# A change to a kernel

A Trainium2 kernel in Tile for eight cores. Each change is traced through the code before it is run; then its result is given, and at the end why.

## The inputs

From the reference program:

~~~python
D_MODEL = 1024
BATCH = 1
SEQ = 512
DEPTH = 1
CHUNK = 64
RET_HEADS = 8
RET_QK_DIM = 64
RET_V_DIM = 128
DSA_HEADS = 8
DSA_HEAD_DIM = 64
DSA_KV_LATENT = 128
IDX_HEADS = 8
IDX_DIM = 64
IDX_TOPK = 256
Q_BLOCK = 128
N_BUCKETS = 32
MAX_DISTANCE = 128
N_GROUPS = 4
EXPERTS_PER_GROUP = 4
N_EXPERTS = N_GROUPS * EXPERTS_PER_GROUP
EXPERT_FF = 256
EXPERT_TOPK = 2
MOE_BLOCK = 4096
ROPE_BASE = 10000.0
NORM_EPS = 1e-6
GN_EPS = 1e-5
IN_SPLITS = (RET_HEADS * RET_QK_DIM, RET_HEADS * RET_QK_DIM, RET_HEADS * RET_V_DIM, RET_HEADS * RET_V_DIM,
             DSA_HEADS * DSA_HEAD_DIM, DSA_KV_LATENT, IDX_HEADS * IDX_DIM, IDX_DIM, IDX_HEADS)
D_IN = sum(IN_SPLITS)
kernel_name = "chunk_causal_retention_dsa_hmoe_block"
_drawn_inputs = setup_float32
def setup_float32(seed: int = 0) -> dict:
    key = jax.random.key(0)
    ks = jax.random.split(key, 24)
    f = jnp.float32
    L, D = DEPTH, D_MODEL
    RV = RET_HEADS * RET_V_DIM
    DV = DSA_HEADS * DSA_HEAD_DIM
    def nrm(k, shape, scale):
        return jax.random.normal(k, shape, f) * scale
    def gain(k, shape):
        return 1.0 + 0.05 * jax.random.normal(k, shape, f)
    return {
        "x": nrm(ks[0], (BATCH, SEQ, D), 1.0),
        "c": nrm(ks[1], (BATCH, D), 1.0),
        "w_ada": nrm(ks[2], (L, D, 6 * D), 0.5 * D ** -0.5),
        "b_ada": nrm(ks[3], (L, 6 * D), 0.01),
        "norm_mix_g": gain(ks[4], (L, D)),
        "w_in": nrm(ks[5], (L, D, D_IN), D ** -0.5),
        "ret_gn_g": gain(ks[6], (L, RV)),
        "dsa_kv_norm_g": gain(ks[7], (L, DSA_KV_LATENT)),
        "w_dsa_kv_up": nrm(ks[8], (L, DSA_KV_LATENT, 2 * DSA_HEAD_DIM), DSA_KV_LATENT ** -0.5),
        "rel_bias": nrm(ks[9], (N_BUCKETS, DSA_HEADS), 0.5),
        "w_ret_out": nrm(ks[10], (L, RV, D), RV ** -0.5),
        "w_dsa_out": nrm(ks[11], (L, DV, D), DV ** -0.5),
        "w_gate": nrm(ks[12], (L, D, 2 * D), D ** -0.5),
        "b_gate": nrm(ks[13], (L, 2 * D), 0.01),
        "w_o": nrm(ks[14], (L, D, D), D ** -0.5),
        "norm_ffn_g": gain(ks[15], (L, D)),
        "w_group_router": nrm(ks[16], (L, D, N_GROUPS), D ** -0.5),
        "b_group_router": nrm(ks[17], (L, N_GROUPS), 0.01),
        "w_expert_router": nrm(ks[18], (L, D, N_EXPERTS), D ** -0.5),
        "b_expert_router": nrm(ks[19], (L, N_EXPERTS), 0.01),
        "w_exp_gate": nrm(ks[20], (L, N_EXPERTS, D, EXPERT_FF), D ** -0.5),
        "w_exp_up": nrm(ks[21], (L, N_EXPERTS, D, EXPERT_FF), D ** -0.5),
        "w_exp_down": nrm(ks[22], (L, N_EXPERTS, EXPERT_FF, D), EXPERT_FF ** -0.5),
        "norm_final_g": gain(ks[23], (D,)),
    }
def setup_float32(seed=0):
    import zlib
    import numpy as np
    out = dict(_drawn_inputs(seed))
    spreads = {}
    factors = {'b_ada': 4.94,
     'norm_mix_g': 3.725,
     'ret_gn_g': 8.0,
     'dsa_kv_norm_g': 8.0,
     'rel_bias': 4.734,
     'b_gate': 8.0,
     'norm_ffn_g': 3.402,
     'b_group_router': 8.0,
     'b_expert_router': 35.953}
    for name, (base, spread) in spreads.items():
        noise = np.random.default_rng([zlib.crc32(name.encode()), seed]).standard_normal(out[name].shape)
        drawn = base * np.exp(spread * noise) if base else spread * noise
        out[name] = __import__('jax').numpy.asarray(drawn.astype(out[name].dtype))
    for name, factor in factors.items():
        out[name] = (out[name] * factor).astype(out[name].dtype)
    return out
def setup_inputs():
    return {k: jnp.asarray(v).astype(jnp.bfloat16) for k, v in setup_float32(0).items()}
~~~

## The kernel

This version passes the check below. Parts that the changes do not touch are left out, as marked.

~~~python
import math
import ml_dtypes
import numpy as np
import concourse.bass as bass
from concourse import mybir
AF = mybir.ActivationFunctionType
ALU = mybir.AluOpType
AX = mybir.AxisListType
BF = mybir.dt.bfloat16
F16 = mybir.dt.float16
F32 = mybir.dt.float32
I16 = mybir.dt.int16
ALL = [list(range(8))]
RING = ("core_a", "core_b", "hbm")
NEG = -30000.0
NBIAS = 584
ROUNDS = 4
LEVELS = 5 ** ROUNDS
def input_shard_spec():
    return {
        "c": (None, RING),
        "w_ada": (None, RING, None),
        "w_gate": (None, None, RING),
        "b_gate": (None, RING),
        "ret_gn_g": (None, RING),
        "w_exp_gate": (None, RING, None, None),
        "w_exp_up": (None, RING, None, None),
        "w_exp_down": (None, RING, None, None),
    }
def _rel_bucket(rel):
    n = np.abs(rel)
    nf = np.maximum(n, 1).astype(np.float32)
    large = 8 + (np.log(nf / np.float32(8)) / np.float32(math.log(128 / 8)) * np.float32(8)).astype(np.int32)
    large = np.minimum(large, 15)
    return (rel > 0).astype(np.int32) * 16 + np.where(n < 8, n, large)
def _tables():
# ... lines 37 to 39 left out
    E = np.zeros((128, 4, 128))
# ... lines 41 to 43 left out
    for par in range(2):
# ... lines 45 to 56 left out
    for par in range(2):
# ... lines 58 to 74 left out
    t["cos"] = np.tile(np.cos(ang), (4, 1))
    t["sin"] = np.tile(np.sin(ang), (4, 1))
# ... lines 77 to 85 left out
    t["iota"] = np.tile(np.arange(8), (128, 1))
# ... lines 87 to 116 left out
SHARE = dict(
    rl="C8", wa2="C8", w2="C8", ys="D8", wvgg="D8", wa1="G4", hfg="I4", wA="E20", wo="E20", wdo="B8",
    P="G4", hid="G4", sl="H4", PT="I4", hb="I4", sd="H4",
    hf="f2a", u32="f2a", mixa="f2a", hgf="f2b", xn="f2b", mixb="f2b", junk="f2c", vf="f2c", vm="f2d", xoT="f2g", Ef="f2e", gb="f2e",
)
def kernel(tc, ins, outs):
    nc = tc.nc
    V, S, G, T, SP = nc.vector, nc.scalar, nc.gpsimd, nc.tensor, nc.sync
# ... lines 125 to 132 left out
    scr = nc.dram_tensor("bias_scr", [8, NBIAS], BF)
# ... lines 134 to 136 left out
    wada = ins["w_ada"].rearrange("l p d -> (l p) d")
    win = ins["w_in"].rearrange("l (k p) d -> p (l k) d", p=128)
    from contextlib import ExitStack
    with ExitStack() as es:
        sb = es.enter_context(tc.sbuf_pool(name="sb", bufs=1))
        pp = es.enter_context(tc.psum_pool(name="pp", bufs=4))
        def st(shape, dt, name):
            return sb.tile(shape, dt, name=name, tag=SHARE.get(name, name))
        def ps(shape, name, dt=F32, tag="ps"):
            return pp.tile(shape, dt, name=name, tag=tag)
        m1 = st([128, 16], F32, "m1"); m1g = st([128, 8, 16], F32, "m1g")
        m2 = st([128, 32], F32, "m2"); m2g = st([128, 8, 32], F32, "m2g")
        ikx = st([128, 64], F32, "ikx"); ikg = st([128, 8, 64], F32, "ikg")
        lax = st([128, 64], F16, "lax"); lag = st([128, 8, 64], F16, "lag")
        uo = st([128, 2, 8, 64], F16, "uo"); uG = st([128, 8, 8, 64], F16, "uG")
        rt_s = st([128, 8, 64], F16, "rt_s"); rt_r = st([128, 8, 64], F16, "rt_r")
        gt_s = st([128, 8, 2, 64], F16, "gt_s"); gt_r = st([128, 8, 2, 64], F16, "gt_r")
        u2 = [st([128, 4, 64], BF, f"u2{i}") for i in range(2)]; ug = [st([128, 8, 4, 64], BF, f"ug{i}") for i in range(2)]
        gT = st([16, 64], F16, "gT"); gTg = st([16, 8, 64], F16, "gTg")
        yr = [st([128, 8, 4, 64], BF, f"yr{i}") for i in range(2)]
        os_ = st([64, 1024], BF, "os_"); og = nc.dram_tensor("og_dram", [64, 8, 1024], BF)
        cc = es.enter_context(tc.collective(
            replica_groups=ALL,
            shared_outs=[t[:] for t in (m1g, m2g, ikg, lag, uG, rt_r, gt_r, ug[0], ug[1], gTg, yr[0], yr[1])] + [og[:, :, :]],
            sems=13))
        sems = list(cc.sems)
        def gather(dst, src, i):
            inc = cc.remote_dma_broadcast_einops(dst, src, remote_sem=sems[i], repeat="R p f -> S p R f")
            cc.wait_inc(sems[i], inc, acquire=[dst])
        def a2a(dst, src, i):
            inc = cc.remote_dma_broadcast_einops(dst, src, remote_sem=sems[i], rearrange="R p S f -> S p R f")
            cc.wait_inc(sems[i], inc, acquire=[dst])
        def gate(ap):
            G.memset(ap, 0.0)
        es.enter_context(tc.manual_schedule())
        identb = st([128, 128], BF, "identb")
# ... lines 173 to 184 left out
        for a, b in ((0, 768), (768, 1408), (1408, 2048)):
            SP.dma_start(wa1[:, a:b], wada[:, a:b])
        pid = SP.partition_id()
        xo = st([64, 1024], BF, "xo")
        SP.dma_start(xo[:], x2.rearrange("(j c i) d -> c j i d", j=8, c=8)[bass.ds(pid, 1)].rearrange("o j i d -> (o j) i d"))
        wA = st([128, 8, 1224], BF, "wA")
        wdq, wdkv, wiq, wik, wiw = wA[:, :, 0:512], wA[:, :, 512:640], wA[:, :, 640:1152], wA[:, :, 1152:1216], wA[:, :, 1216:1224]
        for k in range(8):
            SP.dma_start(wA[:, k, 512:], win[:, k, 3584:4296])
        Ef = st([64, 512], F32, "Ef")
        SP.dma_start(Ef[:], ef_d[:, :])
        blob = st([128, blob_np.shape[1]], F16, "blob")
# ... lines 197 to 199 left out
        def C(nm_):
            a, n = cols[nm_]
            return blob[:, a:a + n]
# ... lines 203 to 205 left out
        SP.dma_start(relb[:], ins["rel_bias"][:, :])
        hot = st([32, NBIAS], BF, "hot")
        SP.dma_start(hot[:], hot_d[bass.ds(pid, 1)].rearrange("o b m -> b (o m)"))
        wkv = st([128, 128], BF, "wkv")
        SP.dma_start(wkv[:], ins["w_dsa_kv_up"].rearrange("l p d -> p (l d)"))
        wqk = st([128, 8, 2, 64], BF, "wqk")
        for s in range(2):
            SP.dma_start(wqk[:, :, s], win[:, :, s * 512:(s + 1) * 512].rearrange("p k (c d) -> p k c d", c=8)[:, :, bass.ds(pid, 1), :].rearrange("p k o d -> p k (o d)"))
        iqbd = st([128, 4, 2, 4, 16], F32, "iqbd")
        dqbd = st([128, 4, 2, 4, 16], F16, "dqbd")
        wsel = st([128, 4, 4, 2, 16], F32, "wsel")
        mhalf = st([128, 8], F32, "mhalf")
        V.memset(mhalf[:], -0.5)
        V.memset(iqbd[:], 0.0)
        V.memset(dqbd[:], 0.0)
        V.memset(wsel[:], 0.0)
        onesf = st([128, 128], F32, "onesf")
        V.memset(onesf[:], 1.0)
        lo = st([128, 1], F32, "lo")
        V.memset(lo[:], 0.0)
        wps = ps([128, 256], "wps", tag="lg")
        def heat(n):
            for _ in range(n):
                T.matmul(wps[:], warm[:, 0:128], warm[:], start=True, stop=True)
        heat(5)
        cps = ps([128, 1], "cps")
        T.matmul(cps[:], crow[:], oneb[:], start=True, stop=True)
        heat(4)
        cth = st([128, 1], F32, "cth"); scT = st([128, 2], F16, "scT"); scF = st([128, 1], F32, "scF"); cT = st([128, 1], F32, "cT")
        S.activation(cth[:], cps[:], AF.Tanh, scale=0.5)
        V.tensor_scalar(cT[:], cps[:], 0.5, None, op0=ALU.mult)
        V.scalar_tensor_tensor(scF[:], cth[:], 1.0, cT[:], op0=ALU.add, op1=ALU.mult)
        V.tensor_copy(scT[:, 0:1], scF[:])
        V.tensor_tensor(scT[:, 1:2], scF[:], scT[:, 0:1], op=ALU.subtract)
        mps = ps([128, 16, 2], "mps")
        for m in range(16):
            T.matmul(mps[:, m], wa1[:, m * 128:(m + 1) * 128], scT[:], start=True, stop=True)
        V.tensor_reduce(m1[:], mps[:], axis=AX.X, op=ALU.add)
        gather(m1g[:], m1[:], 0)
        junk = st([128, 1024], BF, "junk")
        ss = st([64, 3], F32, "ss"); msx = st([64, 1], F32, "msx"); rstd = st([64, 1], F32, "rstd")
        S.activation(junk[0:64, 0:512], xo[:, 0:512], AF.Square, accum_out=ss[:, 0:1])
        V.scalar_tensor_tensor(junk[0:64, 512:], xo[:, 512:], 1.0, xo[:, 512:], op0=ALU.mult, op1=ALU.mult, accum_out=ss[:, 1:2])
        G.tensor_tensor(ss[:, 2:3], ss[:, 0:1], ss[:, 1:2], op=ALU.add)
# ... lines 250 to 265 left out
        vT = st([128, 96], F32, "vT")
        V.tensor_copy(vT[:], vps[:])
        ident = st([128, 128], F16, "ident")
# ... lines 269 to 294 left out
        for a in range(2):
            for k in range(8):
                T.matmul(ikp[:], wikw[:, k].rearrange("p a b -> p (a b)"), uo[:, a, k], start=(a == 0 and k == 0), stop=(a == 1 and k == 7))
        S.copy(ikx[:], ikp[:])
        gather(ikg[:], ikx[:], 1)
        gather(uG[:].rearrange("p r k q -> p r (k q)"), uo[:, 0].rearrange("p k q -> p (k q)"), 2)
        gate(blob[0:1, nc2:nc2 + 2])
        def loadw(dst, src, nk, wid):
            for k in range(0, nk, 2):
                SP.dma_start(dst[:, k, 0:704], src[:, k, 0:704])
                SP.dma_start(dst[:, k + 1, 0:704], src[:, k + 1, 0:704])
                SP.dma_start(dst[:, k:k + 2, 704:wid], src[:, k:k + 2, 704:wid])
        wvgg = st([128, 8, 4, 128], BF, "wvgg")
        wvg = wvgg[:, :, 0:2]
        wg = wvgg[:, :, 2:4].rearrange("p k a b -> p k (a b)")
        SP.dma_start(blob[:, nc2:nc3], blob_d[:, nc2:nc3])
        for s in (1, 0):
            SP.dma_start(wvg[:, :, s], win[:, :, 1024 + s * 1024:2048 + s * 1024].rearrange("p k (c d) -> p k c d", c=8)[:, :, bass.ds(pid, 1), :].rearrange("p k o d -> p k (o d)"))
            if s:
                SP.dma_start(blob[:, nc3:], blob_d[:, nc3:])
        for k in range(0, 8, 2):
            SP.dma_start(wA[:, k:k + 2, 0:512], win[:, k:k + 2, 3072:3584])
        dec = st([128, 512], F16, "dec")
        SP.dma_start(dec[:], dec_d[bass.ds(pid, 1)].rearrange("o p f -> p (o f)"))
        for a, b in ((0, 3), (3, 6), (6, 8)):
            SP.dma_start(wg[:, a:b], ins["w_gate"].rearrange("l (k p) d -> p (l k) d", p=128)[:, a:b])
        ikf = ikg[:].rearrange("p c (j i) -> p j c i", j=8)
        iwp = ps([64, 8], "iwp")
        for a in range(2):
            for k in range(8):
                T.matmul(iwp[:], uo[:, a, k], wiw[:, k], start=(a == 0 and k == 0), stop=(a == 1 and k == 7))
        iw = st([64, 8], F32, "iw")
        V.tensor_copy(iw[:], iwp[:])
        qp = ps([128, 4, 4, 16], "iqp")
        for m in range(4):
            for a in range(2):
                for k in range(8):
                    T.matmul(qp[:, m].rearrange("p a b -> p (a b)"), wiq[:, k, m * 128:(m + 1) * 128], uo[:, a, k], start=(a == 0 and k == 0), stop=(a == 1 and k == 7))
            if m % 2:
                for par in range(2):
                    pr = slice(par * 64, par * 64 + 64)
                    S.copy(iqbd[pr, :, par, m - 1:m + 1], qp[pr, m - 1:m + 1].rearrange("p m t q -> p t m q"))
        wx = ps([128, 4, 8], "wx")
        for t in range(1, 4):
            T.matmul(wx[:, t], Ef[:, t * 128:(t + 1) * 128], iw[:], start=True, stop=True)
        kvp = ps([64, 128], "kvp")
        for k in range(8):
            T.matmul(kvp[:], uo[:, 0, k], wdkv[:, k], start=(k == 0), stop=(k == 7))
        kss = st([64, 1], F32, "kss"); kms = st([64, 1], F32, "kms"); krs = st([64, 1], F32, "krs"); jk2 = st([64, 128], BF, "jk2")
        S.activation(jk2[:], kvp[:], AF.Square, accum_out=kss[:])
        G.tensor_scalar(kms[:], kss[:], 1.0 / 128, 1e-6, op0=ALU.mult, op1=ALU.add)
        G.tensor_tensor(krs[:], kms[:], mhalf[0:64, 0:1], op=ALU.pow)
        lat = st([64, 128], F16, "lat")
        wxm = st([128, 3, 8], F32, "wxm")
        V.tensor_tensor(wxm[:], wx[:, 1:4], C("hm").unsqueeze(1).to_broadcast([128, 3, 8]), op=ALU.mult)
        wcol = st([128, 3], F32, "wcol")
# ... lines 351 to 355 left out
        def spm(t):
            W = 128 * (t + 1)
            sp_ = ps([128, W], f"sp{t}", tag="lg")
            T.matmul(sp_[:], iqbd[:, t].rearrange("p a b c -> p (a b c)"), ikf[:, 0:2 * (t + 1)], start=True, stop=True)
            if t % 2:
                S.activation(rl[:, t, :W], sp_[:], AF.Relu)
            else:
                V.tensor_scalar(rl[:, t, :W], sp_[:], 0.0, None, op0=ALU.max)
        def scm(t):
            W = 128 * (t + 1)
            T.matmul(scp[:, :W], wsel[:, t].rearrange("p a b c -> p (a b c)"), rl[:, t, :W], start=(t == 3), stop=(t == 1))
        spm(3)
        spm(2)
        S.activation(lat[:], kvp[:], AF.Copy, scale=krs[:])
        scm(3)
        spm(1)
        scm(2)
        ltp = ps([128, 64], "ltp", F16)
        T.transpose(ltp[:], lat[:], ident[0:64, 0:64])
        S.activation(lax[:], ltp[:], AF.Copy, scale=vT[:, 83:84])
        gather(lag[:], lax[:], 3)
        scm(1)
        mn = st([128, 1], F32, "mn"); mx = st([128, 1], F32, "mx"); rng = st([128, 1], F32, "rng"); rsc = st([128, 1], F32, "rsc")
        V.tensor_reduce(mn[:], scp[:], axis=AX.X, op=ALU.min)
        V.tensor_reduce(mx[:], scp[:], axis=AX.X, op=ALU.max)
        V.tensor_tensor(rng[:], mx[:], mn[:], op=ALU.subtract)
# ... lines 382 to 418 left out
        V.tensor_scalar(chi[:, 0:1], chi[:, 0:1], 7.0, None, op0=ALU.min)
        V.scalar_tensor_tensor(j8[:], C("iota"), chi[:, 0:1], t8[:], op0=ALU.is_equal, op1=ALU.mult, accum_out=th[:])
        msk = st([128, 512], F16, "msk")
        V.tensor_scalar(msk[:], vf[:], th[:], NEG, op0=ALU.is_lt, op1=ALU.mult)
        E = C("Em")
        def uk(k):
            return uG[:, :, k]
        bgh = st([128, 2], F32, "bgh")
        G.tensor_scalar(bgh[:], vT[:, 80:82], 0.5, None, op0=ALU.mult)
        gnh = st([128, 1], F32, "gnh")
        G.tensor_scalar(gnh[:], vT[:, 82:83], 0.5, None, op0=ALU.mult)
        wk2 = st([128, 2, 64], BF, "wk2"); wv2 = st([128, 2, 64], BF, "wv2")
        G.tensor_copy(wk2[:], wkv[:, 0:64].unsqueeze(1).to_broadcast([128, 2, 64]))
        G.tensor_copy(wv2[:], wkv[:, 64:128].unsqueeze(1).to_broadcast([128, 2, 64]))
        qkp = ps([128, 512], "qkp", tag="lg")
        for k in range(8):
            T.matmul(qkp[:], wqk[:, k].rearrange("p a b -> p (a b)"), uk(k), start=(k == 0), stop=(k == 7))
        qkr = st([128, 512], F16, "qkr")
        S.copy(qkr[:].rearrange("p (j c i) -> p j c i", j=8, c=8), qkp[:].rearrange("p (c j i) -> p j c i", j=8, c=8))
        qc = st([128, 512], F16, "qc"); qs = st([128, 512], F16, "qs")
        G.tensor_tensor(qc[:], qkr[:], C("cos"), op=ALU.mult)
        G.tensor_tensor(qs[:], qkr[:], C("sin"), op=ALU.mult)
        ubs = st([8, NBIAS], BF, "ubs")
        for a, b in ((0, 512), (512, NBIAS)):
            up = ps([8, b - a], f"up{a}", tag="lg")
            T.matmul(up[:], relb[:], hot[:, a:b], start=True, stop=True)
            S.copy(ubs[:, a:b], up[:])
        ush = st([128, 512], BF, "ush")
        sv = scr[:, :]
        S.dma_start(scr[:, :], ubs[:])
        for jj in range(2):
            G.dma_start(ush[64 * jj:64 * jj + 64], bass.AP(tensor=sv.tensor, offset=64 * jj, ap=[[1, 8], [NBIAS, 8], [1, 512]]))
        gp_ = ps([128, 512], "gp_", tag="lg")
        for k in range(8):
            T.matmul(gp_[:], wvg[:, k, 1], uk(k), start=(k == 0), stop=(k == 7))
        gth = st([128, 512], F16, "gth"); gf = st([128, 512], F16, "gf")
        S.activation(gth[:], gp_[:], AF.Tanh, scale=0.5)
        S.activation(gf[:], gp_[:], AF.Copy, scale=gnh[:])
        sg = st([128, 512], F16, "sg")
        G.tensor_tensor(sg[:], gth[:], gf[:], op=ALU.mult)
        G.tensor_tensor(sg[:], sg[:], gf[:], op=ALU.add)
        vp = ps([128, 512], "vp")
        for k in range(8):
            T.matmul(vp[:], wvg[:, k, 0], uk(k), start=(k == 0), stop=(k == 7))
        latT = st([128, 8, 8, 8], F16, "latT")
        S.copy(latT[:], lag[:].rearrange("p c (j i) -> p j c i", j=8))
        rvT = st([128, 512], F16, "rvT")
        S.copy(rvT[:].rearrange("p (j c i) -> p j c i", j=8, c=8), vp[:].rearrange("p (c j i) -> p j c i", j=8, c=8))
        rsm = C("rs").rearrange("p (a b) -> p a b", a=4)
        qkT = []
        for a in range(2):
            rp = ps([64, 512], f"rp{a}")
            T.matmul(rp[:], rsm[:, 2 * a], qc[:], start=True, stop=False)
            T.matmul(rp[:], rsm[:, 2 * a + 1], qs[:], start=False, stop=True)
            q_ = st([64, 512], F16, f"qkT{a}")
            S.copy(q_[:], rp[:])
            qkT.append(q_)
        latf = latT[:].rearrange("p a b c -> p (a b c)")
        qp2 = ps([128, 4, 4, 16], "dqp")
        for m in range(4):
            for k in range(8):
                T.matmul(qp2[:, m].rearrange("p a b -> p (a b)"), wdq[:, k, m * 128:(m + 1) * 128], uo[:, 0, k], start=(k == 0), stop=(k == 7))
        for par in range(2):
            pr = slice(par * 64, par * 64 + 64)
            S.mul(dqbd[pr, :, par], qp2[pr].rearrange("p m t q -> p t m q"), 0.125)
        wa2 = st([128, 4096], BF, "wa2")
        wret = st([128, 8, 1024], BF, "wret")
        loadw(wret, ins["w_ret_out"].rearrange("l (k p) d -> p (l k) d", p=128), 8, 1024)
        for a in range(0, 4096, 1024):
            SP.dma_start(wa2[:, a:a + 1024], wada[:, 2048 + a:3072 + a])
        wdo = st([128, 4, 1024], BF, "wdo")
        loadw(wdo, ins["w_dsa_out"].rearrange("l (k p) d -> p (l k) d", p=128), 4, 1024)
# ... lines 491 to 494 left out
        for t in range(4):
            W = 512 - 128 * t
            rsp = ps([128, W], f"rsp{t}")
            T.matmul(rsp[:], qkT[1][:, t * 128:(t + 1) * 128], qkT[0][:, t * 128:], start=True, stop=True)
            S.copy(sd[:, t, :W], rsp[:])
            G.tensor_tensor(sd[:, t, :W], sd[:, t, :W], dec[:, :W], op=ALU.mult)
        rvp = ps([128, 4, 128], "rvp")
        for t in range(4):
            T.matmul(rvp[:, t], rvT[:, t * 128:(t + 1) * 128], C("cen"), start=True, stop=True)
        rv = st([128, 4, 128], F16, "rv")
        S.copy(rv[:], rvp[:])
        dkp = ps([128, 512], "dkp")
        T.matmul(dkp[:], wk2[:].rearrange("p a b -> p (a b)"), latf, start=True, stop=True)
        dkT = st([128, 512], F16, "dkT")
        S.copy(dkT[:], dkp[:])
        dvp = ps([128, 4, 128], "dvp")
        for t in range(4):
            T.matmul(dvp[:, t], latf[:, t * 128:(t + 1) * 128], wv2[:].rearrange("p a b -> p (a b)"), start=True, stop=True)
        v2 = st([128, 4, 128], F16, "v2")
        S.copy(v2[:], dvp[:])
        gg0 = ps([128, 8, 64], "gg0")
        for k in range(8):
            T.matmul(gg0[:], wg[:, k, 0:128], uk(k), start=(k == 0), stop=(k == 7))
        lgs = []
        for t in range(4):
            W = 128 * (t + 1)
            lg = ps([128, W], f"lg{t}", tag="lg")
            T.matmul(lg[:], dqbd[:, t].rearrange("p a b c -> p (a b c)"), dkT[:, :W], start=True, stop=False)
            T.matmul(lg[:], C("perm"), ush[:, 384 - 128 * t:384 - 128 * t + W], start=False, stop=False)
            if t == 0:
                T.matmul(lg[:], E[:, 0:128], C("neg0"), start=False, stop=True)
            lgs.append(lg)
        rop = ps([128, 4, 128], "rop")
        for m in range(4):
            for t in range(m + 1):
                T.matmul(rop[:, m], sd[:, t, (m - t) * 128:(m - t + 1) * 128], rv[:, t], start=(t == 0), stop=(t == m))
        rsum = st([128, 4], F32, "rsum"); rjk = st([128, 128], BF, "rjk"); rmu = st([128, 2, 4], F32, "rmu")
        for m in range(4):
            S.activation(rjk[:], rop[:, m], AF.Square, accum_out=rsum[:, m:m + 1])
        G.tensor_scalar(rmu[:, 0], rsum[:], 1.0 / 128, 1e-5, op0=ALU.mult, op1=ALU.add)
        G.tensor_tensor(rmu[:, 1], rmu[:, 0], mhalf[:, 0:4], op=ALU.pow)
        on = st([128, 4, 128], F16, "on")
        S.copy(on[:], rop[:])
        for t in (3, 2, 1):
            T.matmul(lgs[t][:], E[:, t * 128:(t + 1) * 128], msk[:, :128 * (t + 1)], start=False, stop=True)
        P = st([128, 4, 512], F16, "P")
        nm = st([128, 4], F32, "nm"); sm = st([128, 4], F32, "sm"); ri = st([128, 4], F32, "ri")
        dgr = st([128, 4, 128], F16, "dgr")
        PT = st([128, 4, 4, 128], F16, "PT")
# ... lines 544 to 546 left out
        def rden(t):
            V.reciprocal(ri[:, t:t + 1], sm[:, t:t + 1])
            V.tensor_scalar(dgr[:, t], ident[:], ri[:, t:t + 1], None, op0=ALU.mult)
        for t in order:
            W = 128 * (t + 1)
            V.tensor_reduce(nm[:, t:t + 1], lgs[t][:], axis=AX.X, op=ALU.max, negate=True)
            S.activation(P[:, t, :W], lgs[t][:], AF.Exp, bias=nm[:, t:t + 1], accum_out=sm[:, t:t + 1])
            if t == 1:
                rden(3)
        mps2 = ps([128, 32, 2], "mps2")
        for m in range(32):
            T.matmul(mps2[:, m], wa2[:, m * 128:(m + 1) * 128], scT[:], start=True, stop=True)
        for m in range(4):
            V.tensor_scalar(rdg[:, m], ident[:], rmu[:, 1, m:m + 1], None, op0=ALU.mult)
            if m == 1:
                rden(2)
        op_ = ps([128, 4, 2, 4, 16], "op_")
        def trp(t):
            ptp = ps([128, t + 1, 128], f"ptp{t}", tag="lg")
            for k in range(t + 1):
                T.matmul(ptp[:, k], P[:, t, k * 128:(k + 1) * 128], dgr[:, t], start=True, stop=True)
            (S.copy if t in (3, 1) else V.tensor_copy)(PT[:, t, 0:t + 1], ptp[:])
        def pv(t):
            for k in range(t + 1):
                T.matmul(op_[:, t].rearrange("p a b c -> p (a b c)"), v2[:, k], PT[:, t, k], start=(k == 0), stop=(k == t))
        trp(3)
        for m in range(4):
            T.matmul(onp[:, m * 128:(m + 1) * 128], on[:, m], rdg[:, m], start=True, stop=True)
        V.tensor_tensor(rt_s[:].rearrange("p c (j i) -> p j c i", j=8), onp[:].rearrange("p (j c i) -> p j c i", j=8, c=8),
                        sg[:].rearrange("p (c j i) -> p j c i", j=8, c=8), op=ALU.mult)
        a2a(rt_r[:], rt_s[:], 4)
        rden(1)
        rden(0)
        trp(2)
        trp(1)
        trp(0)
        S.activation(gt_s[:, :, 0], gg0[:], AF.Tanh, bias=bgh[:, 0:1], scale=0.5)
        gg1 = ps([128, 8, 64], "gg1")
        for k in range(4):
            T.matmul(gg1[:], wg[:, k, 128:256], uk(k), start=(k == 0), stop=False)
        for t in order:
            pv(t)
        for k in range(4, 8):
            T.matmul(gg1[:], wg[:, k, 128:256], uk(k), start=False, stop=(k == 7))
        odT = st([128, 4, 4, 16], F16, "odT")
        for par in range(2):
            pr = slice(par * 64, par * 64 + 64)
            S.copy(odT[pr].rearrange("p m t q -> p t m q"), op_[pr, :, par])
        S.activation(gt_s[:, :, 1], gg1[:], AF.Tanh, bias=bgh[:, 1:2], scale=0.5)
        a2a(gt_r[:].rearrange("p r m q -> p r (m q)"), gt_s[:].rearrange("p r m q -> p r (m q)"), 5)
        m2t = st([128, 32, 2], F32, "m2t")
        V.tensor_copy(m2t[:], mps2[:])
        V.tensor_tensor(m2[:], m2t[:, :, 0], m2t[:, :, 1], op=ALU.add)
        gather(m2g[:], m2[:], 6)
        yrp = ps([128, 8, 64], "yrp")
        for d in range(8):
            for k in range(8):
                T.matmul(yrp[:, d], wret[:, k, d * 128:(d + 1) * 128], rt_r[:, k], start=(k == 0), stop=(k == 7))
        ydp = ps([128, 8, 64], "ydp")
        for d in range(8):
# ... lines 607 to 634 left out
        for a in range(2):
            ks = slice(4 * a, 4 * a + 4)
            V.scalar_tensor_tensor(mixb[:, ks], gv[:, 8 + 4 * a:12 + 4 * a], 1.0, ydp[:, ks], op0=ALU.add, op1=ALU.mult)
            (V if a else G).tensor_tensor(mix[:, ks], mixa[:, ks], mixb[:, ks], op=ALU.add)
        mod2 = st([128, 4, 8], F32, "mod2")
        m2f = mod2[:].rearrange("p s k -> p (s k)")
        V.tensor_reduce(m2f, m2g[:].rearrange("p r m -> p m r"), axis=AX.X, op=ALU.add)
        V.tensor_tensor(m2f, m2f, vT[:, 48:80], op=ALU.add)
        g1h = st([128, 8], F32, "g1h")
        V.tensor_scalar(g1h[:], mod2[:, 0], 0.5, None, op0=ALU.mult)
        gs2 = st([128, 8], F32, "gs2")
        V.scalar_tensor_tensor(gs2[:], mod2[:, 2], 1.0, vT[:, 16:24], op0=ALU.add, op1=ALU.mult)
        aop = ps([128, 8, 64], "aop")
        for a in range(2):
            for d in range(8):
                for k in range(4 * a, 4 * a + 4):
                    T.matmul(aop[:, d], wo[:, k, d * 128:(d + 1) * 128], mix[:, k], start=(d == 0 and k == 0), stop=(d == 7 and k == 7))
        h = st([128, 8, 64], F32, "h")
        ht = st([128, 8, 64], F32, "ht")
        sq = st([128, 8, 64], BF, "sq")
        hg = st([128, 8, 64], F32, "hg")
        sp2 = ps([64, 1], "ssp2")
        for a in range(2):
            ks = slice(4 * a, 4 * a + 4)
            V.tensor_tensor(ht[:, ks], aop[:, ks], g1h[:, ks].unsqueeze(2).to_broadcast([128, 4, 64]), op=ALU.mult)
            V.tensor_tensor(h[:, ks], ht[:, ks], xoT[:, ks], op=ALU.add)
            S.activation(sq[:, ks], h[:, ks], AF.Square)
            for k in range(4 * a, 4 * a + 4):
                T.matmul(sp2[:], sq[:, k], C("ones")[:, 0:1], start=(k == 0), stop=(k == 7))
        V.tensor_tensor(hg[:], h[:], gs2[:].unsqueeze(2).to_broadcast([128, 8, 64]), op=ALU.mult)
        mse = st([64, 2], F32, "mse")
        S.activation(mse[:, 0:1], sp2[:], AF.Copy, bias=1e-6, scale=1.0 / 1024)
        G.tensor_tensor(mse[:, 1:2], mse[:, 0:1], mhalf[0:64, 0:1], op=ALU.pow)
        dgx = st([64, 64], F32, "dgx")
        V.tensor_scalar(dgx[:], identf[0:64, 0:64], mse[:, 1:2], None, op0=ALU.mult)
        rbx = ps([128, 64], "rbx")
        T.matmul(rbx[:], onesf[0:64, :], dgx[:], start=True, stop=True)
        u2f = st([128, 8, 64], F32, "u2f")
        for a in range(2):
            ks = slice(4 * a, 4 * a + 4)
            V.tensor_tensor(hg[:, ks], hg[:, ks], rbx[:].unsqueeze(1).to_broadcast([128, 4, 64]), op=ALU.mult)
            V.tensor_tensor(u2[a][:], hg[:, ks], mod2[:, 1, ks].unsqueeze(2).to_broadcast([128, 4, 64]), op=ALU.add)
            gather(ug[a][:].rearrange("p r k q -> p r (k q)"), u2[a][:].rearrange("p k q -> p (k q)"), 7 + 5 * a)
        V.tensor_tensor(u2f[:], hg[:], mod2[:, 1].unsqueeze(2).to_broadcast([128, 8, 64]), op=ALU.add)
        g2d = st([128, 8, 128], F16, "g2d")
        h16 = st([128, 8, 64], F16, "h16")
        wrf = st([128, 8, 20], F32, "wrf")
        G.tensor_copy(wrf[:], wrt[:])
        brf = st([1, 20], F32, "brf")
        G.tensor_copy(brf[:], brt[:])
        rp_ = ps([64, 20], "rp_")
        for k in range(8):
            T.matmul(rp_[:], u2f[:, k], wrf[:, k], start=(k == 0), stop=False)
        T.matmul(rp_[:], onesf[0:1, 0:64], brf[:], start=False, stop=True)
        gl = st([64, 20], F32, "gl")
        V.tensor_copy(gl[:], rp_[:])
        gmx = st([64, 1], F32, "gmx")
        V.tensor_reduce(gmx[:], gl[:, 0:4], axis=AX.X, op=ALU.max, negate=True)
        ge = st([64, 4], F32, "ge"); gse = st([64, 1], F32, "gse"); gpr = st([64, 1], F32, "gpr")
        S.activation(ge[:], gl[:, 0:4], AF.Exp, bias=gmx[:], accum_out=gse[:])
        gm = st([64, 4], F32, "gm")
        V.tensor_scalar(gm[:], gl[:, 0:4], gmx[:], 0.0, op0=ALU.add, op1=ALU.is_lt)
# ... lines 697 to 717 left out
        def mm(i, w, ks):
            e, f = i // 2, i % 2
            if 0 in ks:
                pabs[i, w] = ps([128, 512], f"p{w}{i}", tag="lg")
            for k in ks:
                T.matmul(pabs[i, w][:], (w1, w3)[w][:, e, k, f * 128:(f + 1) * 128], ug[k // 4][:, :, k % 4], start=(k == 0), stop=(k == 7))
# ... lines 724 to 753 left out
            yp = ps([128, 8, 64], f"yp{d}", tag="lg")
# ... lines 755 to 779 left out
~~~

## The check

Each version is built for the chip and then run in the instruction-level simulator with its race detector on. The run must end, and the outputs must be finite and agree with the reference within bounds. A version can fail by a data race, a semaphore race, a deadlock, NaN or inf, wrong values, a read of memory that it has not written, or a refusal by the build. The simulator fills memory that was never written with NaN and refuses most reads of bytes that still belong to an earlier tile. Tile gives a tile its slot at its first write; tiles of one tag take their slots in the order in which the code first writes them, while other ready work may be reordered; a deadlock over slots is found when the kernel is built.

## Change 1, to the kernel above

~~~diff
--- before.py
+++ after.py
@@ -146,6 +146,7 @@
             return pp.tile(shape, dt, name=name, tag=tag)
         m1 = st([128, 16], F32, "m1"); m1g = st([128, 8, 16], F32, "m1g")
         m2 = st([128, 32], F32, "m2"); m2g = st([128, 8, 32], F32, "m2g")
+        dq_s = st([128, 8, 64], F16, "dq_s"); dq_r = st([128, 8, 64], F16, "dq_r")
         ikx = st([128, 64], F32, "ikx"); ikg = st([128, 8, 64], F32, "ikg")
         lax = st([128, 64], F16, "lax"); lag = st([128, 8, 64], F16, "lag")
         uo = st([128, 2, 8, 64], F16, "uo"); uG = st([128, 8, 8, 64], F16, "uG")
@@ -157,8 +158,8 @@
         os_ = st([64, 1024], BF, "os_"); og = nc.dram_tensor("og_dram", [64, 8, 1024], BF)
         cc = es.enter_context(tc.collective(
             replica_groups=ALL,
-            shared_outs=[t[:] for t in (m1g, m2g, ikg, lag, uG, rt_r, gt_r, ug[0], ug[1], gTg, yr[0], yr[1])] + [og[:, :, :]],
-            sems=13))
+            shared_outs=[t[:] for t in (m1g, m2g, ikg, lag, uG, rt_r, dq_r, gt_r, ug[0], ug[1], gTg, yr[0], yr[1])] + [og[:, :, :]],
+            sems=14))
         sems = list(cc.sems)
         def gather(dst, src, i):
             inc = cc.remote_dma_broadcast_einops(dst, src, remote_sem=sems[i], repeat="R p f -> S p R f")
@@ -187,10 +188,10 @@
         pid = SP.partition_id()
         xo = st([64, 1024], BF, "xo")
         SP.dma_start(xo[:], x2.rearrange("(j c i) d -> c j i d", j=8, c=8)[bass.ds(pid, 1)].rearrange("o j i d -> (o j) i d"))
-        wA = st([128, 8, 1224], BF, "wA")
-        wdq, wdkv, wiq, wik, wiw = wA[:, :, 0:512], wA[:, :, 512:640], wA[:, :, 640:1152], wA[:, :, 1152:1216], wA[:, :, 1216:1224]
-        for k in range(8):
-            SP.dma_start(wA[:, k, 512:], win[:, k, 3584:4296])
+        wA = st([128, 8, 712], BF, "wA")
+        wdkv, wiq, wik, wiw = wA[:, :, 0:128], wA[:, :, 128:640], wA[:, :, 640:704], wA[:, :, 704:712]
+        for k in range(8):
+            SP.dma_start(wA[:, k], win[:, k, 3584:4296])
         Ef = st([64, 512], F32, "Ef")
         SP.dma_start(Ef[:], ef_d[:, :])
         blob = st([128, blob_np.shape[1]], F16, "blob")
@@ -209,6 +210,8 @@
         wkv = st([128, 128], BF, "wkv")
         SP.dma_start(wkv[:], ins["w_dsa_kv_up"].rearrange("l p d -> p (l d)"))
         wqk = st([128, 8, 2, 64], BF, "wqk")
+        wdh = st([128, 8, 2, 64], BF, "wdh")
+        SP.dma_start(wdh[:, :, 0], win[:, :, 3072:3584].rearrange("p k (c d) -> p k c d", c=8)[:, :, bass.ds(pid, 1), :].rearrange("p k o d -> p k (o d)"))
         for s in range(2):
             SP.dma_start(wqk[:, :, s], win[:, :, s * 512:(s + 1) * 512].rearrange("p k (c d) -> p k c d", c=8)[:, :, bass.ds(pid, 1), :].rearrange("p k o d -> p k (o d)"))
         iqbd = st([128, 4, 2, 4, 16], F32, "iqbd")
@@ -223,8 +226,8 @@
         V.memset(onesf[:], 1.0)
         lo = st([128, 1], F32, "lo")
         V.memset(lo[:], 0.0)
-        wps = ps([128, 256], "wps", tag="lg")
         def heat(n):
+            wps = ps([128, 256], "wps", tag="lg")
             for _ in range(n):
                 T.matmul(wps[:], warm[:, 0:128], warm[:], start=True, stop=True)
         heat(5)
@@ -312,8 +315,6 @@
             SP.dma_start(wvg[:, :, s], win[:, :, 1024 + s * 1024:2048 + s * 1024].rearrange("p k (c d) -> p k c d", c=8)[:, :, bass.ds(pid, 1), :].rearrange("p k o d -> p k (o d)"))
             if s:
                 SP.dma_start(blob[:, nc3:], blob_d[:, nc3:])
-        for k in range(0, 8, 2):
-            SP.dma_start(wA[:, k:k + 2, 0:512], win[:, k:k + 2, 3072:3584])
         dec = st([128, 512], F16, "dec")
         SP.dma_start(dec[:], dec_d[bass.ds(pid, 1)].rearrange("o p f -> p (o f)"))
         for a, b in ((0, 3), (3, 6), (6, 8)):
@@ -325,26 +326,19 @@
                 T.matmul(iwp[:], uo[:, a, k], wiw[:, k], start=(a == 0 and k == 0), stop=(a == 1 and k == 7))
         iw = st([64, 8], F32, "iw")
         V.tensor_copy(iw[:], iwp[:])
-        qp = ps([128, 4, 4, 16], "iqp")
         for m in range(4):
+            if m % 2 == 0:
+                qp = ps([128, 2, 4, 16], f"iqp{m}")
             for a in range(2):
                 for k in range(8):
-                    T.matmul(qp[:, m].rearrange("p a b -> p (a b)"), wiq[:, k, m * 128:(m + 1) * 128], uo[:, a, k], start=(a == 0 and k == 0), stop=(a == 1 and k == 7))
+                    T.matmul(qp[:, m % 2].rearrange("p a b -> p (a b)"), wiq[:, k, m * 128:(m + 1) * 128], uo[:, a, k], start=(a == 0 and k == 0), stop=(a == 1 and k == 7))
             if m % 2:
                 for par in range(2):
                     pr = slice(par * 64, par * 64 + 64)
-                    S.copy(iqbd[pr, :, par, m - 1:m + 1], qp[pr, m - 1:m + 1].rearrange("p m t q -> p t m q"))
+                    S.copy(iqbd[pr, :, par, m - 1:m + 1], qp[pr].rearrange("p m t q -> p t m q"))
         wx = ps([128, 4, 8], "wx")
         for t in range(1, 4):
             T.matmul(wx[:, t], Ef[:, t * 128:(t + 1) * 128], iw[:], start=True, stop=True)
-        kvp = ps([64, 128], "kvp")
-        for k in range(8):
-            T.matmul(kvp[:], uo[:, 0, k], wdkv[:, k], start=(k == 0), stop=(k == 7))
-        kss = st([64, 1], F32, "kss"); kms = st([64, 1], F32, "kms"); krs = st([64, 1], F32, "krs"); jk2 = st([64, 128], BF, "jk2")
-        S.activation(jk2[:], kvp[:], AF.Square, accum_out=kss[:])
-        G.tensor_scalar(kms[:], kss[:], 1.0 / 128, 1e-6, op0=ALU.mult, op1=ALU.add)
-        G.tensor_tensor(krs[:], kms[:], mhalf[0:64, 0:1], op=ALU.pow)
-        lat = st([64, 128], F16, "lat")
         wxm = st([128, 3, 8], F32, "wxm")
         V.tensor_tensor(wxm[:], wx[:, 1:4], C("hm").unsqueeze(1).to_broadcast([128, 3, 8]), op=ALU.mult)
         wcol = st([128, 3], F32, "wcol")
@@ -366,15 +360,19 @@
             T.matmul(scp[:, :W], wsel[:, t].rearrange("p a b c -> p (a b c)"), rl[:, t, :W], start=(t == 3), stop=(t == 1))
         spm(3)
         spm(2)
-        S.activation(lat[:], kvp[:], AF.Copy, scale=krs[:])
         scm(3)
         spm(1)
         scm(2)
-        ltp = ps([128, 64], "ltp", F16)
-        T.transpose(ltp[:], lat[:], ident[0:64, 0:64])
-        S.activation(lax[:], ltp[:], AF.Copy, scale=vT[:, 83:84])
-        gather(lag[:], lax[:], 3)
         scm(1)
+        kvp = ps([64, 128], "kvp")
+        for k in range(8):
+            T.matmul(kvp[:], uo[:, 0, k], wdkv[:, k], start=(k == 0), stop=(k == 7))
+        kss = st([64, 1], F32, "kss"); kms = st([64, 1], F32, "kms"); krs = st([64, 1], F32, "krs"); jk2 = st([64, 128], BF, "jk2")
+        S.activation(jk2[:], kvp[:], AF.Square, accum_out=kss[:])
+        G.tensor_scalar(kms[:], kss[:], 1.0 / 128, 1e-6, op0=ALU.mult, op1=ALU.add)
+        G.tensor_tensor(krs[:], kms[:], mhalf[0:64, 0:1], op=ALU.pow)
+        lat = st([64, 128], F16, "lat")
+        S.activation(lat[:], kvp[:], AF.Copy, scale=krs[:])
         mn = st([128, 1], F32, "mn"); mx = st([128, 1], F32, "mx"); rng = st([128, 1], F32, "rng"); rsc = st([128, 1], F32, "rsc")
         V.tensor_reduce(mn[:], scp[:], axis=AX.X, op=ALU.min)
         V.tensor_reduce(mx[:], scp[:], axis=AX.X, op=ALU.max)
@@ -425,6 +423,7 @@
             return uG[:, :, k]
         bgh = st([128, 2], F32, "bgh")
         G.tensor_scalar(bgh[:], vT[:, 80:82], 0.5, None, op0=ALU.mult)
+        G.tensor_copy(wdh[:, :, 1], wdh[:, :, 0])
         gnh = st([128, 1], F32, "gnh")
         G.tensor_scalar(gnh[:], vT[:, 82:83], 0.5, None, op0=ALU.mult)
         wk2 = st([128, 2, 64], BF, "wk2"); wv2 = st([128, 2, 64], BF, "wv2")
@@ -433,11 +432,20 @@
         qkp = ps([128, 512], "qkp", tag="lg")
         for k in range(8):
             T.matmul(qkp[:], wqk[:, k].rearrange("p a b -> p (a b)"), uk(k), start=(k == 0), stop=(k == 7))
+        ltp = ps([128, 64], "ltp", F16)
+        T.transpose(ltp[:], lat[:], ident[0:64, 0:64])
+        S.activation(lax[:], ltp[:], AF.Copy, scale=vT[:, 83:84])
+        gather(lag[:], lax[:], 3)
+        dqp = ps([128, 512], "dqp", tag="lg")
+        for k in range(8):
+            T.matmul(dqp[:], wdh[:, k].rearrange("p a b -> p (a b)"), uk(k), start=(k == 0), stop=(k == 7))
         qkr = st([128, 512], F16, "qkr")
         S.copy(qkr[:].rearrange("p (j c i) -> p j c i", j=8, c=8), qkp[:].rearrange("p (c j i) -> p j c i", j=8, c=8))
         qc = st([128, 512], F16, "qc"); qs = st([128, 512], F16, "qs")
         G.tensor_tensor(qc[:], qkr[:], C("cos"), op=ALU.mult)
         G.tensor_tensor(qs[:], qkr[:], C("sin"), op=ALU.mult)
+        a2a(dq_r[:], dq_s[:], 13)
+        S.mul(dq_s[:].rearrange("p c q -> p (c q)"), dqp[:], 0.125)
         ubs = st([8, NBIAS], BF, "ubs")
         for a, b in ((0, 512), (512, NBIAS)):
             up = ps([8, b - a], f"up{a}", tag="lg")
@@ -445,9 +453,7 @@
             S.copy(ubs[:, a:b], up[:])
         ush = st([128, 512], BF, "ush")
         sv = scr[:, :]
-        S.dma_start(scr[:, :], ubs[:])
-        for jj in range(2):
-            G.dma_start(ush[64 * jj:64 * jj + 64], bass.AP(tensor=sv.tensor, offset=64 * jj, ap=[[1, 8], [NBIAS, 8], [1, 512]]))
+        G.dma_start(scr[:, :], ubs[:])
         gp_ = ps([128, 512], "gp_", tag="lg")
         for k in range(8):
             T.matmul(gp_[:], wvg[:, k, 1], uk(k), start=(k == 0), stop=(k == 7))
@@ -457,6 +463,8 @@
         sg = st([128, 512], F16, "sg")
         G.tensor_tensor(sg[:], gth[:], gf[:], op=ALU.mult)
         G.tensor_tensor(sg[:], sg[:], gf[:], op=ALU.add)
+        for jj in range(2):
+            G.dma_start(ush[64 * jj:64 * jj + 64], bass.AP(tensor=sv.tensor, offset=64 * jj, ap=[[1, 8], [NBIAS, 8], [1, 512]]))
         vp = ps([128, 512], "vp")
         for k in range(8):
             T.matmul(vp[:], wvg[:, k, 0], uk(k), start=(k == 0), stop=(k == 7))
@@ -474,13 +482,6 @@
             S.copy(q_[:], rp[:])
             qkT.append(q_)
         latf = latT[:].rearrange("p a b c -> p (a b c)")
-        qp2 = ps([128, 4, 4, 16], "dqp")
-        for m in range(4):
-            for k in range(8):
-                T.matmul(qp2[:, m].rearrange("p a b -> p (a b)"), wdq[:, k, m * 128:(m + 1) * 128], uo[:, 0, k], start=(k == 0), stop=(k == 7))
-        for par in range(2):
-            pr = slice(par * 64, par * 64 + 64)
-            S.mul(dqbd[pr, :, par], qp2[pr].rearrange("p m t q -> p t m q"), 0.125)
         wa2 = st([128, 4096], BF, "wa2")
         wret = st([128, 8, 1024], BF, "wret")
         loadw(wret, ins["w_ret_out"].rearrange("l (k p) d -> p (l k) d", p=128), 8, 1024)
@@ -498,6 +499,9 @@
             T.matmul(rsp[:], qkT[1][:, t * 128:(t + 1) * 128], qkT[0][:, t * 128:], start=True, stop=True)
             S.copy(sd[:, t, :W], rsp[:])
             G.tensor_tensor(sd[:, t, :W], sd[:, t, :W], dec[:, :W], op=ALU.mult)
+        for par in range(2):
+            pr = slice(par * 64, par * 64 + 64)
+            S.copy(dqbd[pr, :, par], dq_r[pr].rearrange("p (m a) (t q) -> p a t m q", a=2, t=4)[:, par])
         rvp = ps([128, 4, 128], "rvp")
         for t in range(4):
             T.matmul(rvp[:, t], rvT[:, t * 128:(t + 1) * 128], C("cen"), start=True, stop=True)
@@ -512,9 +516,6 @@
             T.matmul(dvp[:, t], latf[:, t * 128:(t + 1) * 128], wv2[:].rearrange("p a b -> p (a b)"), start=True, stop=True)
         v2 = st([128, 4, 128], F16, "v2")
         S.copy(v2[:], dvp[:])
-        gg0 = ps([128, 8, 64], "gg0")
-        for k in range(8):
-            T.matmul(gg0[:], wg[:, k, 0:128], uk(k), start=(k == 0), stop=(k == 7))
         lgs = []
         for t in range(4):
             W = 128 * (t + 1)
@@ -524,19 +525,15 @@
             if t == 0:
                 T.matmul(lg[:], E[:, 0:128], C("neg0"), start=False, stop=True)
             lgs.append(lg)
+        for t in (3, 2, 1):
+            T.matmul(lgs[t][:], E[:, t * 128:(t + 1) * 128], msk[:, :128 * (t + 1)], start=False, stop=True)
         rop = ps([128, 4, 128], "rop")
         for m in range(4):
             for t in range(m + 1):
                 T.matmul(rop[:, m], sd[:, t, (m - t) * 128:(m - t + 1) * 128], rv[:, t], start=(t == 0), stop=(t == m))
-        rsum = st([128, 4], F32, "rsum"); rjk = st([128, 128], BF, "rjk"); rmu = st([128, 2, 4], F32, "rmu")
-        for m in range(4):
-            S.activation(rjk[:], rop[:, m], AF.Square, accum_out=rsum[:, m:m + 1])
-        G.tensor_scalar(rmu[:, 0], rsum[:], 1.0 / 128, 1e-5, op0=ALU.mult, op1=ALU.add)
-        G.tensor_tensor(rmu[:, 1], rmu[:, 0], mhalf[:, 0:4], op=ALU.pow)
-        on = st([128, 4, 128], F16, "on")
-        S.copy(on[:], rop[:])
-        for t in (3, 2, 1):
-            T.matmul(lgs[t][:], E[:, t * 128:(t + 1) * 128], msk[:, :128 * (t + 1)], start=False, stop=True)
+        gg0 = ps([128, 8, 64], "gg0")
+        for k in range(8):
+            T.matmul(gg0[:], wg[:, k, 0:128], uk(k), start=(k == 0), stop=(k == 7))
         P = st([128, 4, 512], F16, "P")
         nm = st([128, 4], F32, "nm"); sm = st([128, 4], F32, "sm"); ri = st([128, 4], F32, "ri")
         dgr = st([128, 4, 128], F16, "dgr")
@@ -553,9 +550,13 @@
             S.activation(P[:, t, :W], lgs[t][:], AF.Exp, bias=nm[:, t:t + 1], accum_out=sm[:, t:t + 1])
             if t == 1:
                 rden(3)
-        mps2 = ps([128, 32, 2], "mps2")
-        for m in range(32):
-            T.matmul(mps2[:, m], wa2[:, m * 128:(m + 1) * 128], scT[:], start=True, stop=True)
+        rsum = st([128, 4], F32, "rsum"); rjk = st([128, 128], BF, "rjk"); rmu = st([128, 2, 4], F32, "rmu")
+        for m in range(4):
+            S.activation(rjk[:], rop[:, m], AF.Square, accum_out=rsum[:, m:m + 1])
+        G.tensor_scalar(rmu[:, 0], rsum[:], 1.0 / 128, 1e-5, op0=ALU.mult, op1=ALU.add)
+        G.tensor_tensor(rmu[:, 1], rmu[:, 0], mhalf[:, 0:4], op=ALU.pow)
+        on = st([128, 4, 128], F16, "on")
+        S.copy(on[:], rop[:])
         for m in range(4):
             V.tensor_scalar(rdg[:, m], ident[:], rmu[:, 1, m:m + 1], None, op0=ALU.mult)
             if m == 1:
@@ -588,6 +589,9 @@
             pv(t)
         for k in range(4, 8):
             T.matmul(gg1[:], wg[:, k, 128:256], uk(k), start=False, stop=(k == 7))
+        mps2 = ps([128, 32, 2], "mps2")
+        for m in range(32):
+            T.matmul(mps2[:, m], wa2[:, m * 128:(m + 1) * 128], scT[:], start=True, stop=True)
         odT = st([128, 4, 4, 16], F16, "odT")
         for par in range(2):
             pr = slice(par * 64, par * 64 + 64)
@@ -649,6 +653,7 @@
             for d in range(8):
                 for k in range(4 * a, 4 * a + 4):
                     T.matmul(aop[:, d], wo[:, k, d * 128:(d + 1) * 128], mix[:, k], start=(d == 0 and k == 0), stop=(d == 7 and k == 7))
+        heat(8)
         h = st([128, 8, 64], F32, "h")
         ht = st([128, 8, 64], F32, "ht")
         sq = st([128, 8, 64], BF, "sq")
@@ -662,6 +667,7 @@
             for k in range(4 * a, 4 * a + 4):
                 T.matmul(sp2[:], sq[:, k], C("ones")[:, 0:1], start=(k == 0), stop=(k == 7))
         V.tensor_tensor(hg[:], h[:], gs2[:].unsqueeze(2).to_broadcast([128, 8, 64]), op=ALU.mult)
+        heat(7)
         mse = st([64, 2], F32, "mse")
         S.activation(mse[:, 0:1], sp2[:], AF.Copy, bias=1e-6, scale=1.0 / 1024)
         G.tensor_tensor(mse[:, 1:2], mse[:, 0:1], mhalf[0:64, 0:1], op=ALU.pow)
@@ -678,6 +684,7 @@
         V.tensor_tensor(u2f[:], hg[:], mod2[:, 1].unsqueeze(2).to_broadcast([128, 8, 64]), op=ALU.add)
         g2d = st([128, 8, 128], F16, "g2d")
         h16 = st([128, 8, 64], F16, "h16")
+        heat(14)
         wrf = st([128, 8, 20], F32, "wrf")
         G.tensor_copy(wrf[:], wrt[:])
         brf = st([1, 20], F32, "brf")
~~~

### Trace

1. Hunks in order.
- `dq_s`, `dq_r`: two new tiles `[128, 8, 64]` F16, 1024 bytes per partition each, own tags.
- Collective: `dq_r[:]` joins `shared_outs`, and `sems` goes from 13 to 14.
- `wA` shrinks from 1224 to 712 columns and `wdq` goes; `wdkv`, `wiq`, `wik`, `wiw` are re-based.
- `wdh` `[128, 8, 2, 64]` is new, half 0 loaded by SP.
- `wps` moves inside `heat`, one `lg` tile per call.
- The late load of `wA[..., 0:512]` goes.
- `iqp` becomes two tiles, `iqp0` and `iqp2`.
- `kvp` and the latent chain move after `scm(1)`; `ltp`, `lax` and gather 3 move after `qkp`.
- `G.tensor_copy(wdh[:, :, 1], wdh[:, :, 0])` is added.
- New `dqp` (tag `lg`), `a2a(dq_r, dq_s, 13)`, and `S.mul` into `dq_s`.
- The `scr` store goes from S to G, and the `ush` loads move after `sg`.
- `qp2` and its `S.mul` go; `dqbd` is filled from `dq_r`.
- `gg0`, the mask matmuls, the `rsum`/`on` block and `mps2` move.
- `heat(8)`, `heat(7)`, `heat(14)` are added.

2. Semaphores. Do the indices fit? Used before: 0 to 6, 7 and 12 (`7 + 5 * a`), and others in left-out lines within 13. Index 13 is the fourteenth of `sems=14`, so it is new and shared with nothing printed.

3. `wA` re-basing. Old columns 512, 640, 1152, 1216 less 512 give 0, 128, 640, 704, and the end is 712. Source 3584:4296 is 712 wide. Each slice matches. Tag `E20` is shared with `wo`; if `wo` is 8 x 1024 BF, as its indices suggest, the slot falls from 19584 to 16384 bytes. New tiles add 2048 + 2048 bytes, so net growth is about 896 bytes. The full total cannot be formed.

4. `wdh`. The source `win[:, :, 3072:3584]` is split into 8 heads of 64 columns, and `pid` selects one; `pid` is set earlier on SP. Half 0 is written by that DMA, half 1 by the G copy from SBUF to SBUF, and both precede the `dqp` matmuls in the code. The stationary operand is 128 columns and the result is `[128, 512]` F32, one bank. Partitions 0-63 and 64-127 both hold the core's head.

5. `iqp`. For m = 0 the new tile `iqp0` takes `qp[:, 0]`; m = 1 writes `qp[:, 1]` and then copies `qp[pr]` to `iqbd[pr, :, par, 0:2]`. At m = 3 the same happens with `iqp2` and 2:4. Shapes are `[64, 4, 2, 16]` on both sides. Closed by `if m % 2 == 0`.

6. Latent chain. `lat` is written by `S.activation(lat[:], kvp[:], ...)` before `T.transpose(ltp[:], lat[:], ...)`; `lax` is written before `gather(lag[:], lax[:], 3)`; `latT` reads `lag` later still. `uo` and `wdkv` are written before `kvp`. Here each send follows its producer.

7. The new exchange. The lines are, in code order:
`a2a(dq_r[:], dq_s[:], 13)`
`S.mul(dq_s[:].rearrange("p c q -> p (c q)"), dqp[:], 0.125)`.
Question: who writes `dq_s` before the send reads it? The declaration `dq_s = st(...)` writes nothing. No memset of `dq_s` is among the added lines, and the name is new in this version, so no left-out unchanged line can write it. The only writer is the `S.mul` on the next line.

8. Could dependency tracking reorder the two? Dependencies are taken from the order in which instructions are traced. The send is traced first as a read, and `S.mul` is then a write after that read. The edge therefore makes the write wait for the send, not the reverse. On every schedule the read comes first. The edge orders the pair, so this is not a race.

9. Compare the other exchanges: `a2a(rt_r[:], rt_s[:], 4)` follows the `V.tensor_tensor(rt_s...)` that writes it, and `a2a(gt_r...)` follows both `gt_s` activations. For 13 the order is opposite. The tile also has no slot yet at that read, since a slot comes with the first write. The read has no bytes that belong to `dq_s`: either it is rejected as a read of an unwritten tile, or it reads NaN fill.

10. What would follow if it ran: `dq_r` on every core takes unwritten bytes, `dqbd[pr, :, par]` copies them, and `lgs[t]` multiplies them with `dkT`. A second possible form is a cycle: the send waits for a slot that only `S.mul` gives, while `S.mul` waits for the send. The printed lines do not show which way the builder handles it; the root in every form is the read before any write.

11. Layout, had the order been right: `dq_r[p, R, q]` holds head R, and `"p (m a) (t q) -> p a t m q"` with `[:, par]` gives head 2m + par and `[64, 4, 4, 16]`, matching `dqbd[pr, :, par]`. `dqbd` off-blocks come from the memset. No second fault here.

12. `lg` slots, 4 banks. `qkp`, `dqp`, `up0`, `up512`, then `gp_` needs the slot of `qkp`, released by the `qkr` copy, which precedes it on S. Then `lg0` to `lg3` reuse freed slots, and `ptp3` takes one after an Exp. No cycle by itself.

13. `ps` slots from `rop`: `rop`, `gg0`, `onp` (its tag is left out), `gg1`, `op_`, `mps2`. `rop` is freed by `S.copy(on[:], rop[:])`, and `gg0` by the first `gt_s` activation, both ahead of the tiles that follow. Nothing circular appears in the printed lines.

14. `ush`. The `scr` store and both loads now sit on the G queue. Queue order does not order DMAs, as the Trainium skill's DMA page says; a completion wait is needed, and Tile generates it if it tracks `scr`. The store was on another queue before, so the dependency was already needed across engines. `ush` is read only in the `lg` loop, after the loads.

15. `heat` calls. Each `wps` is written with `start=True` from `warm` and never read; `warm` is written before `heat(5)`. The tile is freed after its last matmul. No hazard is seen.

16. Weighing. The certain fault is the send of `dq_s` ahead of its only writer. It is met at build or at the send, before NaN can reach an output. Forecast: a read of memory never written is the first failure; NaN and a slot deadlock are the less likely forms of the same fault.

Verdict before the run: it reads memory that it has not written, or goes out of bounds (chance of passing: 3 in 100).

### Result

The version read memory that it had not written, or went out of bounds.

~~~text
concourse.bass_interp.WorkerFailure: Worker process crashed during simulation: 1 (exit code 1), 2 (exit code 1), 3 (exit code 1), 4 (exit code 1), 6 (exit code 1), 7 (exit code 1)
Worker 1 raised RuntimeError: Attempt to read data for sbuf tensor dq_s_104 (id: 10) accessed memory that's uninitialized
(The other workers' errors are in this exception's `raised`, and on stderr.)
~~~

## Trying a fix

Steps 7 to 9 found this fault. The message names `dq_s_104`, the source of `a2a(dq_r[:], dq_s[:], 13)`, read uninitialized on worker 1; workers 2, 3, 4, 6 and 7 crashed too, their texts not shown. The repair must put `S.mul`, the only writer, ahead of that send.

~~~diff
--- before.py
+++ after.py
@@ -445,6 +445,6 @@
         G.tensor_tensor(qc[:], qkr[:], C("cos"), op=ALU.mult)
         G.tensor_tensor(qs[:], qkr[:], C("sin"), op=ALU.mult)
+        S.mul(dq_s[:].rearrange("p c q -> p (c q)"), dqp[:], 0.125)
         a2a(dq_r[:], dq_s[:], 13)
-        S.mul(dq_s[:].rearrange("p c q -> p (c q)"), dqp[:], 0.125)
         ubs = st([8, NBIAS], BF, "ubs")
         for a, b in ((0, 512), (512, NBIAS)):
~~~

With `S.mul` traced first, the send depends on the write of all 512 columns of `dq_s`, and `dqbd` reads `dq_r` after the count on semaphore 13. No tile or semaphore is added, and the build already got past space and slots. What remains is what the early stop hid: a wrong layout in the `dqbd` copy, or a race of the first remote write into `dq_r`, which has its own tag and no earlier use. Chance of passing: 84 in 100.

The patched version passed the check.

The run confirms that the swap lets the whole change pass the check; the patched version was not run on a chip. The patch cures the fault and gives up no part of the change. The send now waits for the `dqp` matmuls and `S.mul`, an order that the data needs. The layout of the `dqbd` copy and the `heat` calls passed only together with the rest, so no single hunk is proven alone.

## Why change 1 failed

Tile takes dependencies from the order in which the code traces accesses, so a send must be written after the write of its source. Before the change `qp2` fed `dqbd` on the same core, with no send between.

A chip would compute wrong values (not run): by the code, old SBUF bytes would reach `dq_r`, `dqbd` and the `lgs` logits in place of the queries.

The trace in hindsight. Step 7 decided it, and step 8 gave the direction of the dependency. Step 9 is wrong where it says "The read has no bytes that belong to `dq_s`": the message names that tensor as the thing read, so the read did address it, and its bytes were unwritten. The result closes step 10's doubt about a slot cycle: the program was built and simulated, and stopped at the read before NaN could travel. The pass of the patched version bears out step 11's layout. Steps 2, 13 and 15 rest partly on left-out lines (other semaphore indices, the tag of `onp`, the writer of `warm`). Step 3's growth holds if `wo` has the size assumed there: 2048 + 2048 - 3200 = 896 bytes.

To carry over. When a change adds or moves an exchange, find every write that supplies the bytes sent and check that each stands before the send in the code, because Tile derives the dependency from that order and `acquire=[dst]` covers only the receiving buffer.
